# A change to a kernel

A Trainium2 kernel in Tile. Each change is traced through the code before it is run; then its result is given, and at the end why.

## The inputs

From the reference program:

~~~python
D_MODEL = 1024
BATCH = 1
SEQ = 512
DEPTH = 1
POOL_WINDOWS = (2, 4, 8, 16)
POOL_GROUPS = 4
POOL_GROUP_DIM = 128
POOL_WIDTH = POOL_GROUPS * POOL_GROUP_DIM
ATTN_HEADS = 8
ATTN_HEAD_DIM = 128
ATTN_WIDTH = ATTN_HEADS * ATTN_HEAD_DIM
KV_DIM = ATTN_HEAD_DIM
IDX_HEADS = 4
IDX_DIM = 64
TOPK_MAX = 256
Q_BLOCK = 128
N_BUCKETS = 32
MAX_DISTANCE = 128
N_MEM = 256
MEM_HEADS = 4
MEM_HEAD_DIM = 128
MEM_WIDTH = MEM_HEADS * MEM_HEAD_DIM
D_FF = -(-8 * D_MODEL // (3 * 256)) * 256
EPS = 1e-6
IN_SPLITS = (POOL_WIDTH, ATTN_WIDTH, KV_DIM, KV_DIM, IDX_HEADS * IDX_DIM, IDX_DIM, IDX_HEADS, D_MODEL, D_MODEL)
IN_WIDTH = sum(IN_SPLITS)
DEPTH_2 = 2
HEAD_DIM = 64
ATTN_WIDTH_2 = D_MODEL
N_Q_HEADS = ATTN_WIDTH_2 // HEAD_DIM
N_KV_HEADS = N_Q_HEADS // 4
Q_PER_KV = N_Q_HEADS // N_KV_HEADS
KV_WIDTH = N_KV_HEADS * HEAD_DIM
WINDOW = 128
ATTN_BLOCK = 128
D_INNER = D_MODEL
SSM_HEAD_DIM = 64
N_SSM_HEADS = D_INNER // SSM_HEAD_DIM
N_SSM_GROUPS = 2
D_STATE = 128
def setup_inputs(seed=0):
    out = dict(first_inputs(seed))
    for name, value in second_inputs(seed + 1).items():
        if name != "x":
            out[name + "_2"] = value
    return out
def setup_inputs(seed=0):
    import zlib
    import numpy as np
    out = dict(_drawn_inputs(seed))
    spreads = {}
    factors = {'norm_mix_post': 3.158,
     'pool_scale': 2.955,
     'norm_mem_pre': 3.69,
     'norm_mem_post': 3.562,
     'norm_ffn_pre': 3.335,
     'norm_ffn_post': 4.828,
     'conv_b_2': 7.653,
     'd_skip_2': 3.964,
     'ssm_norm_w_2': 24.552,
     'sinks_2': 4.912}
    for name, (base, spread) in spreads.items():
        noise = np.random.default_rng([zlib.crc32(name.encode()), seed]).standard_normal(out[name].shape)
        drawn = base * np.exp(spread * noise) if base else spread * noise
        out[name] = __import__('jax').numpy.asarray(drawn.astype(out[name].dtype))
    for name, factor in factors.items():
        out[name] = (out[name] * factor).astype(out[name].dtype)
    return out
~~~

## The kernel

This version passes the check below. Parts that the changes do not touch are left out, as marked.

~~~python
import math
from contextlib import ExitStack
import numpy as np
import concourse.bass as bass
from concourse import mybir
F32 = mybir.dt.float32
F32R = mybir.dt.float32r
AF = mybir.ActivationFunctionType
ALU = mybir.AluOpType
P = 128
S = 512
D = 1024
KD = D // P
NEG = -1.0e30
D_FF = 2816
KF = D_FF // P
ALPHA = 4.0 ** 0.25
SLOPES = [2.0 ** (-0.5 * h) for h in range(1, 17)]
VEC = {}
def _vec_layout():
    off = 0
    for name, n in (
# ... lines 23 to 32 left out
NVEC = _vec_layout()
TAIL = {"mix": 4, "ffn": 4, "l0": 5, "l1": 3}
class Unit:
    def __init__(self, tiles):
        self.tiles = tiles
    def __getitem__(self, idx):
        c = idx[1]
        o = c.start // S
        return self.tiles[o][:, c.start - o * S : c.stop - o * S]
class Kern:
    SLOTS = {"G": 34, "R": 34, "acc": 2, "sq": 2, "ht": 2, "rs": 2}
    HALVES = (slice(0, 256), slice(256, 512))
    def __init__(self, ctx, tc, aps):
        self.ctx, self.tc, self.nc, self.a = ctx, tc, tc.nc, aps
        pool = lambda name, **kw: ctx.enter_context(tc.tile_pool(name=name, **kw))
        self.cp = pool("const", bufs=1)
        self.wp = pool("wts", bufs=3)
        self.rp = pool("acts", bufs=1)
        self.sp = pool("small", bufs=1)
        self.pp = pool("psum", bufs=1, space=bass.MemoryType.PSUM)
        self.dp = pool("scratch", bufs=1, space=bass.MemoryType.DRAM)
        self.n = 0
        self.head = None
    def nm(self, s):
        self.n += 1
        return f"{s}_{self.n}"
    def f(self, tag, dt=F32):
        return self.rp.tile([P, S], dt, tag=tag, bufs=self.SLOTS[tag], name=self.nm(tag))
    def r(self, tag):
        return self.f(tag, F32R)
    def s(self, tag, shape, bufs=1, dt=F32):
        return self.sp.tile(list(shape), dt, tag=tag, bufs=bufs, name=self.nm(tag))
    def ps(self, tag="mm"):
        return self.pp.tile([P, S], F32, tag=tag, bufs={"mm": 4, "lg": 2, "tr": 2}[tag], name=self.nm("ps" + tag))
    def col(self, name, j):
        off, n = VEC[name]
        return self.vec[:, off + j : off + j + 1]
    def weights(self, src, n=1024):
        nc = self.nc
        raw = self.wp.tile([P, 1024], F32, tag="wraw", bufs=3, name=self.nm("wraw"))
        nc.sync.dma_start(raw[:, :n], src)
        hi = self.wp.tile([P, 1024], F32R, tag="whi", bufs=3, name=self.nm("whi"))
        lo = self.wp.tile([P, 1024], F32R, tag="wlo", bufs=3, name=self.nm("wlo"))
        nc.scalar.copy(hi[:, :n], raw[:, :n])
        nc.vector.tensor_tensor(lo[:, :n], raw[:, :n], hi[:, :n].bitcast(F32), ALU.subtract)
        return hi, lo
    def held(self, src, tag, n=1024):
        nc = self.nc
        raw = self.wp.tile([P, 1024], F32, tag="wraw", bufs=3, name=self.nm("wraw"))
        nc.sync.dma_start(raw[:, :n], src)
        his, los = [], []
        for o in range(0, n, S):
            w = min(S, n - o)
            hi, lo = self.r(tag), self.r(tag)
            self.split(raw[:, o : o + w], hi[:, :w], lo[:, :w])
            his.append(hi)
            los.append(lo)
        return Unit(his), Unit(los)
    def split(self, src, hi, lo, scale=None):
        nc = self.nc
        if scale is None:
            nc.scalar.copy(hi, src)
            nc.vector.tensor_tensor(lo, src, hi.bitcast(F32), ALU.subtract)
        else:
            nc.scalar.activation(hi, src, AF.Copy, scale=scale)
            nc.vector.scalar_tensor_tensor(lo, src, scale, hi.bitcast(F32), ALU.mult, ALU.subtract)
    def pair(self, src, tag, scale=None, w=S):
        hi, lo = self.r(tag), self.r(tag)
        self.split(src[:, :w], hi[:, :w], lo[:, :w], scale)
        return hi, lo
    def mm3(self, out, w, xs, m=P, start=True, stop=True, woff=0):
        nc = self.nc
        whi, wlo = w
        n = len(xs)
        for k, (xh, xl) in enumerate(xs):
            c = slice(woff + k * m, woff + (k + 1) * m)
            nc.tensor.matmul(out, whi[:, c], xh, start=start and k == 0, stop=False)
            nc.tensor.matmul(out, whi[:, c], xl, start=False, stop=False)
        self.begin()
        for k, (xh, xl) in enumerate(xs):
            c = slice(woff + k * m, woff + (k + 1) * m)
            nc.tensor.matmul(out, wlo[:, c], xh, start=False, stop=stop and k == n - 1)
    def begin(self):
        if self.head is not None:
            self.pending, self.head = self.head, None
            self.pump(1)
    def units_by_k(self, units, xs, c, each=lambda k: None):
        nc = self.nc
        outs = []
        for i in range(len(units)):
            if i % 2 == 0:
                bank = self.ps()
            outs.append(bank[:, 256 * (i % 2) : 256 * (i % 2) + 256])
        n = len(xs)
        for k, (xh, xl) in enumerate(xs):
            cc = slice(k * P, (k + 1) * P)
            for i, (o, (whi, wlo)) in enumerate(zip(outs, units)):
                nc.tensor.matmul(o, whi[:, cc], xh[:, c], start=k == 0 and i % 2 == 0, stop=False, skip_group_check=True)
                nc.tensor.matmul(o, whi[:, cc], xl[:, c], start=False, stop=False, skip_group_check=True)
                nc.tensor.matmul(o, wlo[:, cc], xh[:, c], start=False, stop=k == n - 1, skip_group_check=True)
            if k == 1:
                self.begin()
            elif k > 1:
                self.pump(1)
            each(k)
        return outs
    def proj(self, src, xs, n=1024, m=P, cols=slice(0, S), w=None):
        w = w or self.weights(src, n)
        pt = self.ps()
        xs = [(a[:, cols], b[:, cols]) for a, b in xs]
        o = pt[:m, : xs[0][0].shape[1]]
        self.mm3(o, w, xs, m)
        return o
    def sumsq(self, src, acc, first, eng=None):
        nc = self.nc
        if first:
            self.last_sq = nc.scalar.activation(acc, src, AF.Square)
        else:
            t = self.f("sq")[:, : acc.shape[1]]
            self.last_sq = nc.scalar.activation(t, src, AF.Square)
            (eng or nc.gpsimd).tensor_tensor(acc, acc, t, ALU.add)
    def rstd(self, rs, acc, eps, scale=1.0):
        nc = self.nc
        pt = self.ps("tr")[:, : acc.shape[1]]
        nc.tensor.matmul(pt, self.ones, acc, start=True, stop=True)
        self.inv_sqrt(rs, pt, acc, eps, scale)
    def tanh(self, out, src, scale=1.0):
        self.ln_set = False
        self.nc.scalar.activation(out, src, AF.Tanh, scale=scale)
# ... lines 162 to 175 left out
        nc.scalar.activation(rs, rs, AF.Exp, scale=-0.5)
# ... lines 177 to 183 left out
        def half(c):
            for k in range(KD):
                self.sumsq(self.x[k][:, c], acc[:, c], k == 0, nc.vector)
            self.rstd(rs[:, c], acc[:, c], 1e-6)
            yield 1
            for k in range(KD):
                t = self.f("ht")[:, c]
                nc.vector.scalar_tensor_tensor(t, self.x[k][:, c], self.col(gname, k), rs[:, c], ALU.mult, ALU.mult)
                self.split(t, h[k][0][:, c], h[k][1][:, c])
                yield 1
        return half
    def pairs(self, tag, n=KD):
        return [(self.r(tag), self.r(tag)) for _ in range(n)]
    def pre_scale(self, gname, h, rows=False):
        nc = self.nc
        acc = self.f("acc")
        rs = self.s("rt", (P, 4), 2) if rows else self.f("G")
        def each(k, c, x):
            g = self.col(gname, k)
            hi, lo = (t[:, c] for t in h[k])
            nc.scalar.activation(hi, x, AF.Copy, scale=g)
            nc.vector.scalar_tensor_tensor(lo, x, g, hi.bitcast(F32), ALU.mult, ALU.subtract)
            self.sumsq(x, acc[:, c], k == 0, nc.vector)
        def end(c):
            if not rows:
                return self.rstd(rs[:, c], acc[:, c], 1e-6)
            pt = self.ps("tr")[:, :2]
            for i in range(2):
                nc.tensor.matmul(pt[:, i : i + 1], acc[:, c][:, i * P : (i + 1) * P], self.ones[:, :1], start=True, stop=True)
            b = c.start // P
            self.inv_sqrt(rs[:, b : b + 2], pt, self.s("ru", (P, 2), 2), 1e-6)
        return each, end, rs
    def pump(self, n=99):
        for _ in range(n):
            if next(self.pending, None) is None:
                break
    def tail(self, load, mm, use, chain, n, hold=False):
        full = slice(0, S)
        a, b = self.HALVES
        steps = [(j, full) for j in range(KD - n)] + [(j, a) for j in range(KD - n, KD)]
        steps += [(j, b) for j in range(KD - n, KD)]
        ws = {}
# ... lines 226 to 240 left out
    def post_norm(self, gname, eps, otag, src, each, end=None, late=4):
        nc = self.nc
        acc, rs = self.f("acc"), self.f("rs")
        os_ = [self.f(otag) for _ in range(KD)]
        def use(j, c, pt):
            nc.scalar.activation(os_[j][:, c], pt, AF.Copy, scale=self.col(gname, j))
            self.sumsq(pt, acc[:, c], j == 0, nc.vector if j >= late else None)
        def chain(c):
            self.rstd(rs[:, c], acc[:, c], eps)
            yield 1
            for k in range(KD):
                t, x = os_[k][:, c], src(k, c)
                nc.vector.tensor_tensor(t, t, rs[:, c], ALU.mult)
                nc.vector.tensor_tensor(x, x, t, ALU.add)
                each(k, c, x)
                if k < KD - 1:
                    yield 1
            if end is not None:
                end(c)
            yield 1
        return use, chain
    def load_x(self):
        xs = []
        for k in range(KD):
            t = self.f("G")
            self.nc.sync.dma_start(t, self.a["xT"][k])
            xs.append(t)
        return xs
    def load(self, name, shape, eng=None, tag=None):
        t = self.cp.tile(list(shape), F32, tag=tag or name, name=name)
        (eng or self.nc.scalar).dma_start(t, self.a[name])
        return t
    def consts(self):
        nc, a = self.nc, self.a
        self.ln_set = True
        nc.scalar.preload_act_table_set("natural_log_exp_and_others")
        self.vec = self.load("vecs", [P, NVEC])
        self.ones = self.cp.tile([P, P], F32, tag="ones", name="ones")
        nc.vector.memset(self.ones, 1.0 / D)
        self.epst = {}
        for i, v in enumerate((1e-6, 4e-6, 1e-5, 4e-5)):
            t = self.cp.tile([P, 1], F32, tag=f"eps{i}", name=f"eps{i}")
            nc.vector.memset(t, v)
            self.epst[v] = t
    def consts2(self):
        eng = self.nc.sync
        self.ident = self.load("ident", [P, P], eng)
        self.cmask = self.load("cmask", [P, P], eng)
        self.invc = self.load("invc", [P, 64], eng)
    def bias_tables(self):
        nc, a = self.nc, self.a
        tab = self.load("table", [32, 8])
        self.v1 = self.dp.tile([8, 640], F32, tag="t1", name="t1")
        self.tv = self.dp.tile([8, P, 640], F32, tag="ts", name="ts")
# ... lines 295 to 302 left out
    def bias_rows(self, i):
        rows = slice(32 * i, 32 * i + 32)
        dst = self.tv[:, rows, :].rearrange("h p c -> p h c")
        self.nc.sync.dma_start(dst, self.v1[:, :].unsqueeze(0).broadcast_to([32, 8, 640]))
    def toeplitz(self, h):
        t = self.f("G")
        sap = self.tv[:, :, :]
        self.nc.scalar.dma_start(t, bass.AP(tensor=sap.tensor, offset=sap.offset + 127 + 640 * P * h, ap=[[639, P], [1, S]]))
        return t
    def topk_scores(self, i, qi, ki, wtok):
        nc = self.nc
        N = (i + 1) * P
# ... lines 315 to 331 left out
    def topk_mask(self, score):
        nc = self.nc
        N = score.shape[1]
# ... lines 335 to 354 left out
    def softmax_rows(self, pt, pr):
        nc = self.nc
        st = self.s("st", (P, 4), 8)
        mx, nm, sm, rc = (st[:, j : j + 1] for j in range(4))
        nc.vector.tensor_tensor_reduce(pr, pt, pr, 1.0, -3.0e38, ALU.add, ALU.max, mx)
        nc.vector.tensor_scalar(nm, mx, -1.0, None, ALU.mult)
        nc.scalar.activation(pr, pr, AF.Exp, bias=nm, accum_out=sm)
        nc.vector.reciprocal(rc, sm)
        nc.vector.tensor_scalar(pr, pr, rc, None, ALU.mult)
    def mixer(self):
        nc, a = self.nc, self.a
        h = self.h
        W = iter(range(32))
        unit = lambda: self.proj(a["w_in"][next(W)], h)
        first = [(self.ps(), 68, self.weights(a["w_idx"], 8 * 68))]
# ... lines 370 to 379 left out
        pt = first[0][0]
        kh, kl = self.r("R"), self.r("R")
# ... lines 382 to 397 left out
        def pool_out(g):
            pt = self.ps()
            self.mm3(pt, pwt, [pooled[g]], woff=g * P)
            t = self.f("ht")
            nc.scalar.activation(t, pt, AF.Copy, scale=self.col("pool_scale", g))
            mixed.append(self.pair(t, "R"))
# ... lines 404 to 427 left out
        pt = unit()
# ... lines 429 to 449 left out
        def logits(hd):
            tb = self.toeplitz(hd)
            prs = {}
            qh, ql = qs[hd]
            for blocks in ((2,), (0, 1), (3,)):
                bank, pts, o = self.ps("lg"), [], 0
                for i in blocks:
                    N = (i + 1) * P
                    pt = bank[:, o : o + N]
                    q = slice(i * P, N)
                    for n, (l, r) in enumerate(((qh, k[0]), (qh, k[1]), (ql, k[0]))):
                        nc.tensor.matmul(pt, l[:, q], r[:, :N], start=n == 0, stop=n == 2)
                    pts.append(pt)
                    o += N
                for i, pt in zip(blocks, pts):
                    pr = self.f("G")[:, : pt.shape[1]]
                    nc.gpsimd.tensor_tensor(pr, tb[:, 384 - P * i :], self.cmask if i == 0 else masks[i], ALU.add)
                    self.softmax_rows(pt, pr)
                    prs[i] = pr
            return prs
        def transposed(prs):
            pts = {}
            for kts in ((0,), (1, 3), (2,)):
                ptt = self.ps("tr")
                w = 0
                for kt in kts:
                    for i in range(kt, 4):
                        nc.tensor.transpose(ptt[:, w : w + P], prs[i][:, kt * P : (kt + 1) * P], self.ident)
                        w += P
                th, tl = self.pair(ptt, "G", w=w)
                w = 0
                for kt in kts:
                    n = S - kt * P
                    pts[kt] = th[:, w : w + n], tl[:, w : w + n]
                    w += n
            return pts
        def values(pts):
            pos = self.ps("mm")
            for kt in range(4):
                th, tl = pts[kt]
                ks = slice(kt * P, (kt + 1) * P)
                o = pos[:, kt * P :]
                nc.tensor.matmul(o, v[0][:, ks], th, start=kt == 0, stop=False, skip_group_check=True)
                nc.tensor.matmul(o, v[0][:, ks], tl, start=False, stop=False, skip_group_check=True)
                nc.tensor.matmul(o, v[1][:, ks], th, start=False, stop=kt == 3, skip_group_check=True)
            return self.pair(pos, "R")
        att, prs = [], None
        for hd in range(9):
# ... lines 498 to 517 left out
        def load(j):
            w = self.weights(a["w_out"][j]) if j < KD - TAIL["mix"] else self.held(a["w_out"][j], "GR"[j % 2])
            if j == 7:
                self.x = self.load_x()
            return w
        use, chain = self.post_norm("norm_mix_post", 4e-6, "R", lambda k, c: self.x[k][:, c], each, end, late=5)
        self.tail(load, lambda j, w, c: self.proj(None, merged, cols=c, w=w), use, chain, TAIL["mix"], True)
    def mem_kv(self):
        nc, a = self.nc, self.a
        self.spill = self.dp.tile([8, P, S], F32, tag="spill", name="spill")
        acc, rs = self.f("acc")[:, :256], self.f("rs")[:, :256]
        ms, pks = [], []
        def load_mem(j):
            t = self.f("R")
            nc.sync.dma_start(t, a["memT"][j])
            ms.extend((t[:, :256], t[:, 256:]))
        def square(k):
            t = self.f("R")[:, :256]
            nc.gpsimd.tensor_tensor(t if k else acc, ms[k], ms[k], ALU.mult)
            if k:
                nc.gpsimd.tensor_tensor(acc, acc, t, ALU.add)
        def raw(src):
            t = self.wp.tile([P, 1024], F32, tag="wraw", bufs=3, name=self.nm("wraw"))
            nc.sync.dma_start(t, src)
            return t
        A, B = self.HALVES
# ... lines 544 to 579 left out
        def key(j):
            t = self.f("ht")[:, :256]
            nc.vector.scalar_tensor_tensor(t, pks[j], P ** -0.5, rs, ALU.mult, ALU.mult)
            k = self.r("R")
            self.split(t, k[:, :256], k[:, 256:])
            nc.scalar.dma_start(self.spill[j], k.bitcast(F32))
# ... lines 586 to 604 left out
    def memory(self):
        nc, a = self.nc, self.a
        h, rs = self.h, self.rs
        A, B = self.HALVES
        q, att = self.pairs("G", 4), self.pairs("R", 4)
        ws = [self.weights(a["w_q_mem"][j]) for j in range(3)]
# ... lines 611 to 616 left out
        def queries(c, each=lambda k: None):
            for j, pt in enumerate(self.units_by_k(ws, h, c, each)):
                self.split(pt, q[j][0][:, c], q[j][1][:, c])
        def logits(hd, c):
            kh, kl = mk[hd]
            qh, ql = q[hd]
            bank = self.ps("lg")
            for i in range(2):
                qq = slice(c.start + i * P, c.start + i * P + P)
                for n, (l, r) in enumerate(((qh, kh), (qh, kl), (ql, kh))):
                    nc.tensor.matmul(bank[:, 256 * i : 256 * i + 256], l[:, qq], r[:, :256], start=n == 0, stop=n == 2)
            st = self.s("st4", (P, 20), 2)
            mx, nm, sm, rc = (st[:, 2 * i : 2 * i + 2] for i in range(4))
            pr = self.f("R")
            nc.vector.tensor_reduce(mx, bank.rearrange("p (b k) -> p b k", b=2), mybir.AxisListType.X, ALU.max)
            r = rs[:, c.start // P : c.start // P + 2]
            nc.vector.scalar_tensor_tensor(nm, mx, -1.0, r, ALU.mult, ALU.mult)
            parts = [pr[:, 256 * i : 256 * i + 256] for i in range(2)]
            for i, p in enumerate(parts):
                nc.scalar.activation(p, bank[:, 256 * i : 256 * i + 256], AF.Exp, bias=nm[:, i : i + 1], scale=r[:, i : i + 1], accum_out=sm[:, i : i + 1])
            nc.vector.reciprocal(rc, sm)
            for i, p in enumerate(parts):
                (nc.vector if i else nc.gpsimd).tensor_scalar(p, p, rc[:, i : i + 1], 1.0, ALU.mult, ALU.mult)
            return parts
        def values(hd, c, prs):
            ptt = self.ps("tr")
            for kt in range(2):
                for i in range(2):
                    nc.tensor.transpose(ptt[:, (2 * kt + i) * P : (2 * kt + i + 1) * P], prs[i][:, kt * P : (kt + 1) * P], self.ident)
            th, tl = self.r("ht"), self.r("sq")
            self.split(ptt, th, tl)
            pos = self.ps("mm")[:, :256]
            for kt in range(2):
                k = slice(256 * kt, 256 * kt + 256)
                vh, vl = (t[:, hd * P : (hd + 1) * P] for t in mv[kt])
                nc.tensor.matmul(pos, vh, th[:, k], start=kt == 0, stop=False)
                nc.tensor.matmul(pos, vh, tl[:, k], start=False, stop=False)
                nc.tensor.matmul(pos, vl, th[:, k], start=False, stop=kt == 1)
            self.split(pos, att[hd][0][:, c], att[hd][1][:, c])
        self.h = self.pairs("G")
        scale, end, self.rs = self.pre_scale("norm_ffn_pre", self.h)
        self.xd = self.dp.tile([KD, P, S], F32, tag="xd", name="xd")
        def each(k, c, x):
            scale(k, c, x)
            nc.scalar.dma_start(self.xd[k][:, c], x)
        def out(j, c):
            o = self.ps()[:, :256]
            self.mm3(o, wo[j // 2], [(x[:, c], y[:, c]) for x, y in att], woff=512 * (j % 2))
            use(j, c, o)
        use, chain = self.post_norm("norm_mem_post", 1e-6, "R", lambda k, c: self.x[k][:, c], each, end)
        queries(A)
        pa, pb = [logits(j, A) for j in range(4)], []
        self.pump()
        for i in range(4, 8):
            nc.sync.dma_start(kv[i].bitcast(F32), self.spill[i])
        wo = [self.held(a["w_o_mem"][0], "G")]
        queries(B, lambda k: values(k // 2, A, pa[k // 2]) if k % 2 else None)
        wo += [self.weights(a["w_o_mem"][1]), self.weights(a["w_o_mem"][2])]
        for j in range(8):
            if j == 4:
                wo.append(self.weights(a["w_o_mem"][3]))
            out(j, A)
            if j < 4:
                pb.append(logits(j, B))
        for j in range(4):
            values(j, B, pb[j])
            if j == 0:
                self.head = chain(A)
                self.begin()
        for j in range(8):
            self.pump(1)
# ... lines 688 to 690 left out
    def ffn(self):
# ... lines 692 to 694 left out
        def gate(fb, c, g, pg=None):
            pg = self.proj(a["w_gate"][fb], h) if pg is None else pg
            nc.vector.tensor_tensor(g, pg, self.rs[:, c], ALU.mult)
            t = self.f("sq")[:, c]
            self.tanh(t, g, scale=0.5)
            nc.vector.scalar_tensor_tensor(g, t, 1.0, g, ALU.add, ALU.mult)
        def up(fb, c, g, pu=None):
            pu = self.proj(a["w_up"][fb], h) if pu is None else pu
            y = self.f("sq")[:, c]
            nc.vector.tensor_tensor(y, pu, self.rs[:, c], ALU.mult)
            nc.vector.tensor_tensor(y, y, g, ALU.mult)
            self.split(y, hid[fb][0][:, c], hid[fb][1][:, c], 0.5)
        full = slice(0, S)
        hid += self.pairs("R", 2)
        g = [self.f("ht") for _ in range(2)]
        first = [self.weights(z) for z in (a["w_gate"][0], a["w_up"][0], a["w_gate"][1])]
        first.append(self.held(a["w_up"][1], "R"))
        for c in self.HALVES:
            for i, pt in enumerate(self.units_by_k(first, h, c)):
                (up if i % 2 else gate)(i // 2, c, g[i // 2][:, c], pt)
            self.pump()
        for fb in range(2, KF):
            hid += self.pairs("R" if fb < 17 else "G", 1)
            g = self.f("ht")
            gate(fb, full, g)
            up(fb, full, g)
        def load(j):
            return [self.weights(a["w_down"][j][:, c * P : min(c + 8, KF) * P], min(8, KF - c) * P) for c in (0, 8, 16)]
        def mm(j, w, cols):
            pt = self.ps()[:, : cols.stop - cols.start]
            for i, c in enumerate((0, 8, 16)):
                self.mm3(pt, w[i], [(x[:, cols], y[:, cols]) for x, y in hid[c : c + 8]], start=i == 0, stop=i == 2)
            return pt
        def src(k, c):
            t = self.s("w256", (P, 256), 9)
            nc.scalar.dma_start(t, self.xd[k][:, c])
            return t
        self.h = self.pairs("G")
        use, chain = self.post_norm("norm_ffn_post", 1e-6, "G", src,
                                    lambda k, c, t: self.split(t, self.h[k][0][:, c], self.h[k][1][:, c]))
        self.tail(load, mm, use, chain, TAIL["ffn"])
    def l2_consts(self):
        nc, a = self.nc, self.a
        self.tril = self.load("tril", [P, P], nc.sync, "cmask")
        self.dist = self.load("dist", [P, 256], nc.sync)
        self.sinks = self.load("sinks", [P, 32], nc.sync)
        self.small = self.load("small16", [16, 4], nc.sync)
        sel = self.load("sel", [48, 16], nc.sync)
        self.sel = self.cp.tile([48, 16], F32R, tag="selr", name="selr")
        nc.vector.tensor_copy(self.sel, sel)
    def hybrid(self, L):
        nc, a = self.nc, self.a
        W = a["w_in2"][L]
# ... lines 748 to 751 left out
        cw0, _ = VEC[f"conv_w{L}"]
        cwh = self.s("cwh", (P, 60))
        nc.vector.tensor_scalar(cwh, self.vec[:, cw0 : cw0 + 60], 0.5, None, ALU.mult)
        def conv(j, tag):
            y, o = self.f("ht"), self.f(tag)
            cw = lambda w: cwh[:, w * 12 + j : w * 12 + j + 1]
            pt = self.proj(W[4 + j], h)
            nc.scalar.activation(y, pt, AF.Identity, scale=cw(3), bias=cwh[:, 48 + j : 49 + j])
            for s in (1, 2, 3):
                nc.vector.scalar_tensor_tensor(y[:, s:], pt[:, : S - s], cw(3 - s), y[:, s:], ALU.mult, ALU.add)
            th = self.f("sq")
            self.tanh(th, y)
            nc.vector.scalar_tensor_tensor(o, th, 1.0, y, ALU.add, ALU.mult)
            return o
        def silu(t, pz):
            self.tanh(t, pz, scale=0.5)
            nc.vector.scalar_tensor_tensor(t, t, 1.0, pz, ALU.add, ALU.mult)
# ... lines 769 to 774 left out
        first = [self.weights(W[24 + j]) for j in range(3)]
        first.append(self.held(W[27], "R"))
        zs = [self.f("R") for _ in range(4)]
# ... lines 778 to 781 left out
        pt = self.ps("lg")[:48]
# ... lines 783 to 787 left out
        BC = [conv(8 + j, "R") for j in range(4)]
        nc.scalar.activation(e, xr, AF.Abs)
        nc.scalar.activation(e, e, AF.Exp, scale=-1.0)
# ... lines 791 to 803 left out
        nc.vector.memset(ahl.bitcast(F32), 0.0)
        self.split(acs, ahl[0:16, :], ahl[32:48, :])
        B, C = BC[:2], BC[2:]
        ptd = self.ps("tr")
        for c in range(4):
            cc = slice(c * P, (c + 1) * P)
            nc.tensor.transpose(ptd[:, c * 16 : c * 16 + 16], dtf[:, cc], self.ident[:16, :16])
            nc.tensor.transpose(ptd[:, 64 + c * 16 : 80 + c * 16], acs[:, cc], self.ident[:16, :16])
        dtt = self.s("dtt", (P, 128))
        nc.vector.tensor_copy(dtt, ptd[:, :128])
        dtok, atok = dtt[:, :64], dtt[:, 64:]
        pl = self.ps("tr")
        nc.tensor.matmul(pl[:, :64], self.ident[:, P - 1 :].broadcast_to([P, P]), atok, start=True, stop=True)
        cdec = self.s("cdec", (P, 64))
        nc.scalar.activation(cdec, pl[:, :64], AF.Exp)
        dend = self.s("dend", (P, 64))
        nc.vector.tensor_tensor(dend, pl[:, :64], atok, ALU.subtract)
        nc.scalar.activation(dend, dend, AF.Exp)
        nc.vector.tensor_tensor(dend, dend, dtok, ALU.mult)
        xs = [conv(0, "G"), conv(1, "G")]
        cb = []
        for g in range(2):
            pt = self.ps("lg")
            for c in range(4):
                cc = slice(c * P, (c + 1) * P)
                nc.tensor.matmul(pt[:, cc], B[g][:, cc], C[g][:, cc], start=True, stop=True)
            t = self.f("R")
            t3, p3 = (z.rearrange("p (c l) -> p c l", l=P) for z in (t, pt))
# ... lines 832 to 848 left out
        def tokens(g):
            for c in range(4):
                cc = slice(c * P, (c + 1) * P)
                ptx = self.ps("tr")
                for j in range(4):
                    nc.tensor.transpose(ptx[:, j * P : (j + 1) * P], xs[4 * g + j][:, cc], self.ident)
                xdt[g, c] = self.f("G")
                o = c * 16 + 8 * g
                nc.vector.tensor_tensor(d3(xdt[g, c]), d3(ptx), bc(dtok, o), ALU.mult)
                if c == 3:
                    break
                xe = self.f("ht")
                nc.vector.tensor_tensor(d3(xe), d3(ptx), bc(dend, o), ALU.mult)
                pst = self.ps("lg")
                nc.tensor.matmul(pst, bt[c][:, g * P : (g + 1) * P], xe, start=True, stop=True)
                prev = self.f("R")
                if c == 0:
                    nc.scalar.copy(prev, pst)
                else:
                    nc.vector.tensor_tensor(d3(prev), d3(prevs[g, c - 1]), bc(cdec, o), ALU.mult)
                    nc.vector.tensor_tensor(prev, prev, pst, ALU.add)
                prevs[g, c] = prev
        for j in range(2, 4):
            xs.append(conv(j, "G"))
        xs.append(conv(4, "G"))
        tokens(0)
        def decay(j):
            ee = self.f("R")
            dfs = []
            for e_ in range(2):
                hd = 2 * j + e_
                pb = self.ps("lg")
                nc.tensor.matmul(pb, self.sel[:, hd : hd + 1].broadcast_to([48, P]), ahl, start=True, stop=True)
                df = self.f("R")
                for c in range(4):
                    cc = slice(c * P, (c + 1) * P)
                    nc.scalar.activation(df[:, cc], pb[:, cc], AF.Relu, bias=atok[:, c * 16 + hd : c * 16 + hd + 1], scale=-1.0)
                rows = slice(64 * e_, 64 * e_ + 64)
                nc.scalar.activation(ee[rows, P:], pb[rows, P:], AF.Exp)
                nc.scalar.activation(df, df, AF.Exp, scale=-1.0)
                (nc.vector if e_ else nc.gpsimd).tensor_tensor(df, df, cb[hd // 8], ALU.mult)
                dfs.append(df)
            return dfs, ee
        def heads(j, ws, ee):
            g = j // 4
            pyd = self.ps("tr")
            for c in range(4):
                cc = slice(c * P, (c + 1) * P)
                for e_ in range(2):
                    hd = (2 * j + e_) % 8
                    nc.tensor.matmul(pyd[64 * e_ : 64 * e_ + 64, cc], xdt[g, c][:, hd * 64 : hd * 64 + 64], ws[e_][:, cc],
                                     start=c == 0, stop=c == 3, skip_group_check=True)
            pyo = self.ps("tr")
            for c in range(1, 4):
                cc = slice(c * P, (c + 1) * P)
                o = (j % 4) * P
                nc.tensor.matmul(pyo[:, cc], prevs[g, c - 1][:, o : o + P], C[g][:, cc], start=c == 1, stop=c == 3, skip_group_check=True)
            y = xs[j]
            nc.vector.scalar_tensor_tensor(y, y, self.col(f"d_skip{L}", j), pyd, ALU.mult, ALU.add)
            nc.vector.tensor_tensor(ee[:, P:], ee[:, P:], pyo[:, P:], ALU.mult)
            nc.vector.tensor_tensor(y[:, P:], y[:, P:], ee[:, P:], ALU.add)
        def gated_norm(g, acc):
            rs = self.f("rs")
            self.rstd(rs, acc, 4e-5, 2.0)
            for i in range(4 * g, 4 * g + 4):
                t = self.f("ht")
                nc.vector.scalar_tensor_tensor(t, xs[i], self.col(f"ssm_norm{L}", i), rs, ALU.mult, ALU.mult)
                cat[8 + i] = self.pair(t, "R")
        cat = [None] * 16
        accs = []
        ws = decay(0)
        for j in range(8):
            g = j // 4
            if j < 3:
                xs.append(conv(5 + j, "G"))
            elif j < 7:
                zs.append(self.f("R"))
                silu(zs[-1], self.proj(W[25 + j], h))
            nxt = decay(j + 1) if j < 7 else None
            if j == 3:
                tokens(1)
            heads(j, *ws)
            ws = nxt
            y = xs[j]
            nc.vector.tensor_tensor(y, y, zs[j], ALU.mult)
            if j == 6:
                gated_norm(0, accs[0])
            if j % 4 == 0:
                accs.append(self.f("acc"))
            self.sumsq(y, accs[-1], j % 4 == 0)
        top, bot = slice(0, 64), slice(64, P)
        kt = []
        for j in range(2):
            pt = self.proj(W[j], h)
            ks = [[self.r("G") for _ in range(2)] for _ in range(2)]
            for (kh, kl), r, o in zip(ks, (top, bot), (bot, top)):
                self.split(pt[r], kh[r], kl[r], 0.125)
                for t in (kh, kl):
                    nc.gpsimd.tensor_copy(t[o], t[r].bitcast(F32))
            kt.append(ks)
        vs = [self.f("G") for _ in range(2)]
        pv = [self.ps("mm") for _ in range(2)]
        for c in range(2):
            wh, wl = self.weights(W[2 + c])
            for t in range(4):
                o = pv[t // 2][:, 256 * (t % 2) : 256 * (t % 2) + 256]
                tt = slice(t * P, (t + 1) * P)
                for kk in range(4):
                    k = 4 * c + kk
                    ws = slice(256 * kk, 256 * kk + 256)
                    st = k == 0 and t % 2 == 0
                    nc.tensor.matmul(o, h[k][0][:, tt], wh[:, ws], start=st, stop=False, skip_group_check=True)
                    nc.tensor.matmul(o, h[k][0][:, tt], wl[:, ws], start=False, stop=False, skip_group_check=True)
                    nc.tensor.matmul(o, h[k][1][:, tt], wh[:, ws], start=False, stop=k == 7, skip_group_check=True)
        for v, pt in zip(vs, pv):
            nc.scalar.copy(v, pt)
        gated_norm(1, accs[1])
        def scores(t, q):
            j, e_ = divmod(t, 2)
            kh, kl = kt[j // 4][e_]
            head = (2 * (j // 4) + e_) * 4 + j % 4
            sink = self.sinks[:, 16 * L + head : 16 * L + head + 1]
            al = self.s("w256", (P, 256), 9)
            nc.gpsimd.tensor_scalar(al, self.dist, -SLOPES[head], 1.0, ALU.mult, ALU.mult)
            st = self.s("st4", (P, 20), 2)
            mx, nm, sm, rc, es = (st[:, 4 * i : 4 * i + 4] for i in range(5))
            pts, prs = [], []
            for b in range(4):
                qq = slice(b * P, (b + 1) * P)
                lo_ = max(0, b - 1) * P
                n = (b + 1) * P - lo_
                kk = slice(lo_, lo_ + n)
                if b % 2 == 0:
                    bank = self.ps("lg")
                pt = bank[:, 256 * (b % 2) : 256 * (b % 2) + n]
                nc.tensor.matmul(pt, q[e_][:, qq], kh[:, kk], start=True, stop=False)
                nc.tensor.matmul(pt, q[e_][:, qq], kl[:, kk], start=False, stop=True)
                pts.append(pt)
            for b, pt in enumerate(pts):
                n = pt.shape[1]
                pr = self.s("w256", (P, 256), 9)[:, :n]
                nc.vector.tensor_tensor_reduce(pr, pt, al[:, 256 - n :], 1.0, sink, ALU.add, ALU.max, mx[:, b : b + 1])
                prs.append(pr)
            nc.vector.tensor_scalar(nm, mx, -1.0, None, ALU.mult)
            for b in range(4):
                nc.scalar.activation(prs[b], prs[b], AF.Exp, bias=nm[:, b : b + 1], accum_out=sm[:, b : b + 1])
            nc.scalar.activation(es, nm, AF.Exp, bias=sink)
            nc.vector.tensor_tensor(sm, sm, es, ALU.add)
            nc.vector.reciprocal(rc, sm)
            for b in range(4):
                (nc.gpsimd if b % 2 else nc.vector).tensor_scalar(prs[b], prs[b], rc[:, b : b + 1], 1.0, ALU.mult, ALU.mult)
            return prs
        def transposed(prs):
            pts = []
            for half in range(2):
                ptt = self.ps("tr")
                w = 0
                for kb in (2 * half, 2 * half + 1):
                    for b in (kb, kb + 1):
                        if b > 3:
                            continue
                        src = prs[b][:, P:] if (b == kb and b > 0) else prs[b][:, :P]
                        nc.tensor.transpose(ptt[:, w : w + P], src, self.ident)
                        w += P
                pt = self.f("sq" if half else "ht")[:, :w]
                nc.scalar.copy(pt, ptt[:, :w])
                pts.append(pt)
            return pts
        def values(j, pts):
            pos = self.ps("mm")
            for kb in range(4):
                for e_ in range(2):
                    pt = pts[e_][kb // 2]
                    pt = pt[:, 256 * (kb % 2) : min(256 * (kb % 2) + 256, pt.shape[1])]
                    c = 256 * (kb % 2) + 64 * (2 * (j // 4) + e_)
                    nc.tensor.matmul(pos[64 * e_ : 64 * e_ + 64, kb * P : kb * P + pt.shape[1]], vs[kb // 2][:, c : c + 64], pt,
                                     start=kb == 0, stop=kb == 3, skip_group_check=True)
            return pos
        def queries(j):
            pt = self.proj(W[16 + j], h)
            qs = [self.r("G") for _ in range(2)]
            for t, r, o in zip(qs, (top, bot), (bot, top)):
                self.split(pt[r], t[r], t[o])
            return qs
        q = queries(0)
        gate, pts = {}, {}
        prs = None
        for t in range(17):
            j, e_ = divmod(t, 2)
            nxt = scores(t, q) if t < 16 else None
            if t:
                pts[t - 1] = transposed(prs)
            if e_ == 1:
                pz = self.proj(W[32 + j], h)
                g = gate[j] = self.f("R")
                self.tanh(g, pz, scale=0.5)
                nc.vector.scalar_tensor_tensor(g, g, 1.0, pz, ALU.add, ALU.mult)
                if j < 7:
                    q = qn
            elif j < 7:
                qn = queries(j + 1)
            if e_ == 0 and t:
                i = j - 1
                pos = values(i, (pts[2 * i], pts[2 * i + 1]))
                nc.vector.tensor_tensor(gate[i], gate[i], pos, ALU.mult)
                cat[i] = self.pair(gate[i], "R", 0.5)
            prs = nxt
        order = list(range(8, 16)) + list(range(8))
        acc, acc2, rs = self.f("acc"), self.f("acc"), self.f("rs")
        vs = [self.f("G") for _ in range(KD)]
        if L == 0:
            self.h = self.pairs("G")
        def load(j):
            return [self.weights(a["w_out2"][L][j][:, i * 1024 : i * 1024 + 1024]) for i in range(2)]
        def mm(j, w, c):
            pt = self.ps()[:, : c.stop - c.start]
            for i in range(2):
                xs_ = [(cat[q][0][:, c], cat[q][1][:, c]) for q in order[8 * i : 8 * i + 8]]
                self.mm3(pt, w[i], xs_, start=i == 0, stop=i == 1)
            return pt
        def use(j, c, pt):
            v = vs[j][:, c]
            nc.vector.scalar_tensor_tensor(v, h[j][0][:, c].bitcast(F32), ALPHA, pt, ALU.mult, ALU.add)
            nc.vector.scalar_tensor_tensor(v, h[j][1][:, c].bitcast(F32), ALPHA, v, ALU.mult, ALU.add)
            eng = nc.vector if j >= KD - 1 - L else nc.gpsimd
            if j == 0:
                eng.tensor_copy(acc[:, c], v)
            else:
                eng.tensor_tensor(acc[:, c], acc[:, c], v, ALU.add)
            self.sumsq(v, acc2[:, c], j == 0, eng)
# ... lines 1079 to 1113 left out
def build(tc, aps):
    with ExitStack() as ctx:
        ctx.enter_context(tc.manual_schedule(engines={mybir.EngineType.SP}))
        k = Kern(ctx, tc, aps)
        k.consts()
        k.mem_kv()
        k.mixer()
        k.l2_consts()
        k.memory()
        k.ffn()
        k.hybrid(0)
        k.hybrid(1)
        k.begin()
        k.pump()
def _units(w):
    K, M = w.shape
    return np.ascontiguousarray(
        w.reshape(K // P, P, M // P, P).transpose(2, 1, 0, 3).reshape(M // P, P, K))
def _rows(w, n):
    K, M = w.shape
    return np.ascontiguousarray(
        w.reshape(K // P // n, n, P, M).transpose(0, 2, 1, 3).reshape(K // P // n, P, n * M))
# ... lines 1136 to 1161 left out
def layout(inp):
    A = {k: np.asarray(v) for k, v in inp.items()}
# ... lines 1164 to 1188 left out
        q, k, v, za, zs, xbc, dt = np.split(w, np.cumsum([1024, 256, 256, 1024, 1024, 1536]), axis=1)
        w2.append(np.concatenate([_units(k), _rows(v, 4), _units(xbc), _units(q[:, perm]), _units(zs), _units(za[:, perm])]))
        wdt.append(_rows(dt, KD)[0])
        wo = A["w_out_2"][l]
# ... lines 1193 to 1209 left out
def kernel(**inputs):
# ... lines 1211 to 1215 left out
    aps = {n: nc.dram_tensor(n, a.shape, mybir.dt.from_np(a.dtype), kind="ExternalInput").ap() for n, a in arrays.items()}
    aps["out"] = nc.dram_tensor("out", (KD, P, S), F32, kind="ExternalOutput").ap()
# ... lines 1218 to 1223 left out
~~~

## The check

Each version is built for the chip and then run in the instruction-level simulator with its race detector on. The run must end, and the outputs must be finite and agree with the reference within bounds. A version can fail by a data race, a semaphore race, a deadlock, NaN or inf, wrong values, a read of memory that it has not written, or a refusal by the build. The simulator fills memory that was never written with NaN and refuses most reads of bytes that still belong to an earlier tile. Tile gives a tile its slot at its first write; tiles of one tag take their slots in the order in which the code first writes them, while other ready work may be reordered; a deadlock over slots is found when the kernel is built.

## Change 1, to the kernel above

~~~diff
--- before.py
+++ after.py
@@ -53,6 +53,7 @@
         self.dp = pool("scratch", bufs=1, space=bass.MemoryType.DRAM)
         self.n = 0
         self.head = None
+        self.piece = 2 * S
     def nm(self, s):
         self.n += 1
         return f"{s}_{self.n}"
@@ -74,7 +75,9 @@
         hi = self.wp.tile([P, 1024], F32R, tag="whi", bufs=3, name=self.nm("whi"))
         lo = self.wp.tile([P, 1024], F32R, tag="wlo", bufs=3, name=self.nm("wlo"))
         nc.scalar.copy(hi[:, :n], raw[:, :n])
-        nc.vector.tensor_tensor(lo[:, :n], raw[:, :n], hi[:, :n].bitcast(F32), ALU.subtract)
+        for o in range(0, n, self.piece):
+            c = slice(o, min(o + self.piece, n))
+            nc.vector.tensor_tensor(lo[:, c], raw[:, c], hi[:, c].bitcast(F32), ALU.subtract)
         return hi, lo
     def held(self, src, tag, n=1024):
         nc = self.nc
@@ -636,7 +639,7 @@
                 nc.scalar.activation(p, bank[:, 256 * i : 256 * i + 256], AF.Exp, bias=nm[:, i : i + 1], scale=r[:, i : i + 1], accum_out=sm[:, i : i + 1])
             nc.vector.reciprocal(rc, sm)
             for i, p in enumerate(parts):
-                (nc.vector if i else nc.gpsimd).tensor_scalar(p, p, rc[:, i : i + 1], 1.0, ALU.mult, ALU.mult)
+                nc.vector.tensor_scalar(p, p, rc[:, i : i + 1], 1.0, ALU.mult, ALU.mult)
             return parts
         def values(hd, c, prs):
             ptt = self.ps("tr")
@@ -658,7 +661,7 @@
         self.xd = self.dp.tile([KD, P, S], F32, tag="xd", name="xd")
         def each(k, c, x):
             scale(k, c, x)
-            nc.scalar.dma_start(self.xd[k][:, c], x)
+            nc.sync.dma_start(self.xd[k][:, c], x)
         def out(j, c):
             o = self.ps()[:, :256]
             self.mm3(o, wo[j // 2], [(x[:, c], y[:, c]) for x, y in att], woff=512 * (j % 2))
@@ -671,13 +674,12 @@
             nc.sync.dma_start(kv[i].bitcast(F32), self.spill[i])
         wo = [self.held(a["w_o_mem"][0], "G")]
         queries(B, lambda k: values(k // 2, A, pa[k // 2]) if k % 2 else None)
-        wo += [self.weights(a["w_o_mem"][1]), self.weights(a["w_o_mem"][2])]
+        wo += [self.held(a["w_o_mem"][j], "R") for j in (1, 2, 3)]
         for j in range(8):
-            if j == 4:
-                wo.append(self.weights(a["w_o_mem"][3]))
             out(j, A)
             if j < 4:
                 pb.append(logits(j, B))
+        self.ahead = [self.weights(z) for z in (a["w_gate"][0], a["w_up"][0], a["w_gate"][1])]
         for j in range(4):
             values(j, B, pb[j])
             if j == 0:
@@ -707,8 +709,7 @@
         full = slice(0, S)
         hid += self.pairs("R", 2)
         g = [self.f("ht") for _ in range(2)]
-        first = [self.weights(z) for z in (a["w_gate"][0], a["w_up"][0], a["w_gate"][1])]
-        first.append(self.held(a["w_up"][1], "R"))
+        first = self.ahead + [self.held(a["w_up"][1], "R")]
         for c in self.HALVES:
             for i, pt in enumerate(self.units_by_k(first, h, c)):
                 (up if i % 2 else gate)(i // 2, c, g[i // 2][:, c], pt)
@@ -727,7 +728,7 @@
             return pt
         def src(k, c):
             t = self.s("w256", (P, 256), 9)
-            nc.scalar.dma_start(t, self.xd[k][:, c])
+            nc.sync.dma_start(t, self.xd[k][:, c])
             return t
         self.h = self.pairs("G")
         use, chain = self.post_norm("norm_ffn_post", 1e-6, "G", src,
@@ -812,6 +813,8 @@
         dtt = self.s("dtt", (P, 128))
         nc.vector.tensor_copy(dtt, ptd[:, :128])
         dtok, atok = dtt[:, :64], dtt[:, 64:]
+        ntok = self.s("ntok", (P, 64))
+        nc.vector.tensor_scalar(ntok, ptd[:, 64:128], -1.0, None, ALU.mult)
         pl = self.ps("tr")
         nc.tensor.matmul(pl[:, :64], self.ident[:, P - 1 :].broadcast_to([P, P]), atok, start=True, stop=True)
         cdec = self.s("cdec", (P, 64))
@@ -872,6 +875,8 @@
             xs.append(conv(j, "G"))
         xs.append(conv(4, "G"))
         tokens(0)
+        for j in range(5, 7):
+            xs.append(conv(j, "G"))
         def decay(j):
             ee = self.f("R")
             dfs = []
@@ -882,11 +887,10 @@
                 df = self.f("R")
                 for c in range(4):
                     cc = slice(c * P, (c + 1) * P)
-                    nc.scalar.activation(df[:, cc], pb[:, cc], AF.Relu, bias=atok[:, c * 16 + hd : c * 16 + hd + 1], scale=-1.0)
+                    nc.scalar.activation(df[:, cc], pb[:, cc], AF.Exp, bias=ntok[:, c * 16 + hd : c * 16 + hd + 1])
                 rows = slice(64 * e_, 64 * e_ + 64)
                 nc.scalar.activation(ee[rows, P:], pb[rows, P:], AF.Exp)
-                nc.scalar.activation(df, df, AF.Exp, scale=-1.0)
-                (nc.vector if e_ else nc.gpsimd).tensor_tensor(df, df, cb[hd // 8], ALU.mult)
+                nc.vector.scalar_tensor_tensor(df, df, 1.0, cb[hd // 8], ALU.min, ALU.mult)
                 dfs.append(df)
             return dfs, ee
         def heads(j, ws, ee):
@@ -914,16 +918,48 @@
                 t = self.f("ht")
                 nc.vector.scalar_tensor_tensor(t, xs[i], self.col(f"ssm_norm{L}", i), rs, ALU.mult, ALU.mult)
                 cat[8 + i] = self.pair(t, "R")
+        top, bot = slice(0, 64), slice(64, P)
+        kt = []
+        def keys(j):
+            pt = self.proj(W[j], h)
+            ks = [[self.r("G") for _ in range(2)] for _ in range(2)]
+            for (kh, kl), r, o in zip(ks, (top, bot), (bot, top)):
+                self.split(pt[r], kh[r], kl[r], 0.125)
+                for t in (kh, kl):
+                    nc.sync.dma_start(t[o], t[r])
+            return ks
+        def token_values():
+            vs = [self.f("G") for _ in range(2)]
+            pv = [self.ps("mm") for _ in range(2)]
+            for c in range(2):
+                wh, wl = self.weights(W[2 + c])
+                for t in range(4):
+                    o = pv[t // 2][:, 256 * (t % 2) : 256 * (t % 2) + 256]
+                    tt = slice(t * P, (t + 1) * P)
+                    for kk in range(4):
+                        k = 4 * c + kk
+                        ws = slice(256 * kk, 256 * kk + 256)
+                        st = k == 0 and t % 2 == 0
+                        nc.tensor.matmul(o, h[k][0][:, tt], wh[:, ws], start=st, stop=False, skip_group_check=True)
+                        nc.tensor.matmul(o, h[k][0][:, tt], wl[:, ws], start=False, stop=False, skip_group_check=True)
+                        nc.tensor.matmul(o, h[k][1][:, tt], wh[:, ws], start=False, stop=k == 7, skip_group_check=True)
+            for v, pt in zip(vs, pv):
+                nc.scalar.copy(v, pt)
+            return vs
         cat = [None] * 16
         accs = []
         ws = decay(0)
         for j in range(8):
             g = j // 4
-            if j < 3:
-                xs.append(conv(5 + j, "G"))
-            elif j < 7:
+            if j == 0:
+                xs.append(conv(7, "G"))
+            elif j < 5:
                 zs.append(self.f("R"))
-                silu(zs[-1], self.proj(W[25 + j], h))
+                silu(zs[-1], self.proj(W[27 + j], h))
+            elif j == 5:
+                vs = token_values()
+            else:
+                kt.append(keys(j - 6))
             nxt = decay(j + 1) if j < 7 else None
             if j == 3:
                 tokens(1)
@@ -936,32 +972,6 @@
             if j % 4 == 0:
                 accs.append(self.f("acc"))
             self.sumsq(y, accs[-1], j % 4 == 0)
-        top, bot = slice(0, 64), slice(64, P)
-        kt = []
-        for j in range(2):
-            pt = self.proj(W[j], h)
-            ks = [[self.r("G") for _ in range(2)] for _ in range(2)]
-            for (kh, kl), r, o in zip(ks, (top, bot), (bot, top)):
-                self.split(pt[r], kh[r], kl[r], 0.125)
-                for t in (kh, kl):
-                    nc.gpsimd.tensor_copy(t[o], t[r].bitcast(F32))
-            kt.append(ks)
-        vs = [self.f("G") for _ in range(2)]
-        pv = [self.ps("mm") for _ in range(2)]
-        for c in range(2):
-            wh, wl = self.weights(W[2 + c])
-            for t in range(4):
-                o = pv[t // 2][:, 256 * (t % 2) : 256 * (t % 2) + 256]
-                tt = slice(t * P, (t + 1) * P)
-                for kk in range(4):
-                    k = 4 * c + kk
-                    ws = slice(256 * kk, 256 * kk + 256)
-                    st = k == 0 and t % 2 == 0
-                    nc.tensor.matmul(o, h[k][0][:, tt], wh[:, ws], start=st, stop=False, skip_group_check=True)
-                    nc.tensor.matmul(o, h[k][0][:, tt], wl[:, ws], start=False, stop=False, skip_group_check=True)
-                    nc.tensor.matmul(o, h[k][1][:, tt], wh[:, ws], start=False, stop=k == 7, skip_group_check=True)
-        for v, pt in zip(vs, pv):
-            nc.scalar.copy(v, pt)
         gated_norm(1, accs[1])
         def scores(t, q):
             j, e_ = divmod(t, 2)
@@ -996,7 +1006,7 @@
             nc.vector.tensor_tensor(sm, sm, es, ALU.add)
             nc.vector.reciprocal(rc, sm)
             for b in range(4):
-                (nc.gpsimd if b % 2 else nc.vector).tensor_scalar(prs[b], prs[b], rc[:, b : b + 1], 1.0, ALU.mult, ALU.mult)
+                nc.vector.tensor_scalar(prs[b], prs[b], rc[:, b : b + 1], 1.0, ALU.mult, ALU.mult)
             return prs
         def transposed(prs):
             pts = []
@@ -1030,6 +1040,7 @@
             for t, r, o in zip(qs, (top, bot), (bot, top)):
                 self.split(pt[r], t[r], t[o])
             return qs
+        self.piece = S
         q = queries(0)
         gate, pts = {}, {}
         prs = None
@@ -1053,6 +1064,7 @@
                 nc.vector.tensor_tensor(gate[i], gate[i], pos, ALU.mult)
                 cat[i] = self.pair(gate[i], "R", 0.5)
             prs = nxt
+        self.piece = 2 * S
         order = list(range(8, 16)) + list(range(8))
         acc, acc2, rs = self.f("acc"), self.f("acc"), self.f("rs")
         vs = [self.f("G") for _ in range(KD)]
~~~

### Trace

1. Hunks in order.
- `__init__`: adds `self.piece = 2 * S` (1024).
- `weights`: the subtraction into `lo` (tag "wlo") runs in pieces of `self.piece`.
- `memory.logits`: both halves of `pr` are scaled on the vector engine.
- `memory.each`: the store to `xd` moves from the scalar queue to sync.
- `memory`: `w_o_mem` 1, 2 and 3 are held in tag "R"; `self.ahead` takes three `weights` triples.
- `ffn`: `first` starts from `self.ahead`.
- `ffn.src`: the load from `xd` moves to sync.
- `hybrid`: new small tile `ntok` (P, 64), read from PSUM tile `ptd`, columns 64 to 127.
- `hybrid`: conv 5 and 6 come before `decay`.
- `decay`: Relu and Exp become one Exp with bias `ntok`, then `min` 1.0 and multiply.
- `hybrid`: `keys` and `token_values` become functions called at j = 5, 6, 7. The half copies inside `keys` become sync DMAs.
- `scores`: all four scalings are on vector. `self.piece` is 512 around the attention loop, then 1024.

2. `weights`. With n = 1024 and piece = 1024 there is one trip, slice(0, 1024). With n = 544 (`w_idx`), slice(0, 544). With piece = 512 there are two trips, 0..512 and 512..1024. Every column below n is written, and readers stay below n. `self.piece` is set in `__init__`, before the first `weights`. This closes on `min(o + self.piece, n)`.

3. Scalings. `tensor_scalar(p, p, rc[:, i:i+1], 1.0, ALU.mult, ALU.mult)` has SBUF operands only and was already issued on vector for i = 1. Each writes its own `p`, and `reciprocal(rc, sm)` precedes it as a tracked dependency. Nothing changes in value.

4. `xd`. The write is `nc.sync.dma_start(self.xd[k][:, c], x)` and the read is `nc.sync.dma_start(t, self.xd[k][:, c])`. Are they ordered, now that both are on one queue? The Trainium skill's DMA page says that one queue does not order a read after a write. The order has to come from a completion wait, and `xd` is a Tile-owned DRAM tile, so the write-then-read dependency is tracked and waited for. Both sides are F32, so neither transfer casts.

5. Held `w_o_mem`. For n = 1024, `held` takes two hi and two lo tiles per unit: three units take 12 slots of "R" out of 34. `att` takes 8, `os_` takes 8, and `pa` takes 4, which is 32. `pb` adds 4 more, which is 36, while the four `pa` tiles are free once `queries(B)` has run `values` for A at k = 1, 3, 5, 7. That leaves 12 + 8 + 8 + 4 = 32, plus whatever `mk` and `mv` hold. Where those lie is in left-out lines, so a slot cycle can be neither shown nor excluded. A slot cycle would be met when the schedule is made, after all instructions have been traced.

6. `self.ahead`. Three "wraw", "whi" and "wlo" slots are filled with gate 0, up 0 and gate 1. The following code, `values(j, B, pb[j])`, takes no `weights`. `held(a["w_up"][1], "R")` takes a "wraw" slot, free once the split of ahead's first raw tile is done. `first` keeps its order gate, up, gate, up, so `(up if i % 2 else gate)` still matches. The left-out lines 688 to 694 are not judged.

7. `hybrid`, indices. `xs` starts with conv 0 and 1, then 2, 3, 4, now 5, 6, and at j = 0 conv 7. `tokens(1)` at j = 3 reads `xs[4..7]`, all present. Before, `silu` used W[25+j] for j = 3..6, giving W[28..31]; now W[27+j] for j = 1..4 gives W[28..31]. `zs[4]` is appended at j = 1 and read at j = 4. `kt` gets `keys(0)` at j = 6 and `keys(1)` at j = 7. `vs` is bound at j = 5, and its first reader, `values`, is later. Names are sound.

8. `ntok`. It is vector reading PSUM and writing SBUF, one PSUM input, 64 columns that the four transposes of `acs` wrote. 256 bytes per partition is small growth.

9. `decay`. Before: exp(-max(0, atok - pb)) = exp(min(0, pb - atok)). Now: min(exp(pb - atok), 1), the same function. In the part above the diagonal, pb - atok is positive. Could Exp overflow there? Above about 88 it gives inf, and `min` with 1.0 returns 1. The sizes of `acs` come from left-out lines, so whether an inf appears on the way stays open. It would not reach the output, and it could only be met in the run.

10. `keys`. The tiles are `ks = [[self.r("G") for _ in range(2)] for _ in range(2)]`, and `r` returns `self.f(tag, F32R)`. For e_ = 0, r = top (partitions 0..63) and o = bot (64..127). The split writes `kh[r]` and `kl[r]`, and then the new line is `nc.sync.dma_start(t[o], t[r])`. Source and destination are disjoint partitions of one tile, with shapes [64, 512] both, so bounds and overlap are in order.

11. Is that DMA legal in dtype? Neither side carries `.bitcast(F32)`, so both are float32r. The Trainium skill's DMA page (DMA: Bandwidth & Descriptors) says that a float32r source is read as float32, so a float32r destination always counts as a cast, that casting during a DMA belongs to the GpSimd-issued software path only, and that this split is enforced at build time. `nc.sync` issues on the hardware path. The equal dtypes of the two sides do not help, because the rule names precisely this case.

12. Do other printed DMAs with F32R tiles test the rule? `nc.scalar.dma_start(self.spill[j], k.bitcast(F32))` and `nc.sync.dma_start(kv[i].bitcast(F32), self.spill[i])` both cast the view to F32 first. The removed line `nc.gpsimd.tensor_copy(t[o], t[r].bitcast(F32))` wrote F32R from a compute engine, where rounding is allowed. The new DMA is the only printed one whose destination is F32R. It is reached on the straight path: `hybrid(0)`, j = 6, first half, `t = kh`.

13. `token_values`. The body is the removed block unchanged: two "mm" banks, start only at k = 0 for even t, so each bank's bits are cleared once. Between the call and its copies no other "mm" tile is taken.

14. Ranking. The float32r DMA on the sync queue is certain and independent of schedule; it is met while the instructions are being created. The slot question of step 5 would come after it in the build, and the possible inf of step 9 only in the run. The forecast is a refusal by the build at `nc.sync.dma_start(t[o], t[r])`.

Verdict before the run: the build refuses it (chance of passing: 8 in 100).

### Result

The version was refused by the build.

~~~text
ValueError: only gpsimd can initiate dmas that cast (dtypes that differ, or float32r to float32r), but attempted to cast in_=AP(tensor=Tile(name='G_1756_9302', shape=VecI64([128, 512]), dtype=dt.float32r, base_partition=0, manual_sbuf_range=None, manual_base_name=None, donated_from=None), offset=0, ap=[[512, 64], [1, 512]], const_val=None, runtime_checks=(), dep_tracking_offset=None) to out=AP(tensor=Tile(name='G_1756_9302', shape=VecI64([128, 512]), dtype=dt.float32r, base_partition=0, manual_sbuf_range=None, manual_base_name=None, donated_from=None), offset=32768, ap=[[512, 64], [1, 512]], const_val=None, runtime_checks=(), dep_tracking_offset=None)
  line 1231, in kernel: build(tc, aps)
  line 1136, in build: k.hybrid(0)
  line 962, in hybrid: kt.append(keys(j - 6))
  line 929, in keys: nc.sync.dma_start(t[o], t[r])
~~~

## Trying a fix

Step 11 found this fault: the message's "float32r to float32r" DMA is the first `nc.sync.dma_start(t[o], t[r])` in `keys`, with offset 32768 for partition 64. The repair must give both sides a plain F32 view of the same bytes; no other printed DMA needs it.

~~~diff
--- before.py
+++ after.py
@@ -927,5 +927,5 @@
                 self.split(pt[r], kh[r], kl[r], 0.125)
                 for t in (kh, kl):
-                    nc.sync.dma_start(t[o], t[r])
+                    nc.sync.dma_start(t[o].bitcast(F32), t[r].bitcast(F32))
             return ks
         def token_values():
~~~

Both views are F32, so the copy no longer casts, and it moves the bits that `split` already rounded. The same view already serves the loads into `kv`. In "G", `keys(1)` meets 16 tiles of `h`, 4 of `xs`, 4 of `xdt`, 2 of `vs` and 4 earlier keys: 34 with its own, exactly the slots, if left-out lines hold none. The "R" count in `memory` and a possible inf before `min` remain the main risks. Chance of passing: 77 in 100.

The patched version produced NaN or inf.

~~~text
NonfiniteError: dt.float32@pslg_1646_8683_set:[[512, 128], [1, 128]]_acted has 4119 nonfinite elements, 25.140380859375%
~~~

### A second try, on top of the first

The build now passes, so the first fault is gone and one it hid shows, left open in step 9. The message names a "pslg" tile, 128 partitions by 128 columns, with 4119 of 16384 activation results nonfinite. That shape is `pb[:, cc]` in `decay`, where `AF.Exp` takes pb - atok through `bias=ntok`. Above the diagonal that difference is positive, and beyond about 88 Exp gives inf; 4119 is about half of the 8128 places there. The later `min` with 1.0 would restore 1, but the activation's own result is already refused. The change set this off by replacing Relu with a late `min`. A repair must limit the exponent to 0 before Exp. A vector add of `ntok` with `min` 0.0 does so and keeps a single Exp per element.

~~~diff
--- before.py
+++ after.py
@@ -888,5 +888,6 @@
                 for c in range(4):
                     cc = slice(c * P, (c + 1) * P)
-                    nc.scalar.activation(df[:, cc], pb[:, cc], AF.Exp, bias=ntok[:, c * 16 + hd : c * 16 + hd + 1])
+                    nc.vector.tensor_scalar(df[:, cc], pb[:, cc], ntok[:, c * 16 + hd : c * 16 + hd + 1], 0.0, ALU.add, ALU.min)
+                nc.scalar.activation(df, df, AF.Exp)
                 rows = slice(64 * e_, 64 * e_ + 64)
                 nc.scalar.activation(ee[rows, P:], pb[rows, P:], AF.Exp)
~~~

Every exponent is now at most 0, so Exp stays between 0 and 1 and the later `min` with 1.0 changes nothing. The four slices write all 512 columns of `df` before Exp reads them. Vector and scalar both read `pb`, which Tile orders within the bank, and no tile is added. The remaining risk is a fault later in the run: the schedule was accepted, but the moved key copies and final values are still untested. Chance of passing: 86 in 100.

The patched version passed the check.

The run confirms both edits together under the check, with no chip run; no hunk of change 1 was run alone. The patch cures both faults and gives up `decay`'s Exp straight from PSUM: a vector pass now precedes it, and "min" 1.0 is redundant. "Above the diagonal" is false for the tile: the places where the token of `pb` comes before that of `atok` lie below the diagonal; that the difference is positive there rests on left-out lines. "must limit the exponent to 0" is too strict: while the later `min` stays, any bound from 0 up to short of overflow would do. The first try's "must give both sides a plain F32 view" is too strict as well: the build's message lets GpSimd issue a DMA that casts, and the removed compute copy was accepted.

## Why change 1 failed

The Trainium skill's DMA page decides the first fault: a float32r destination always counts as a cast, and a DMA that casts has to come from GpSimd. The removed copy was a compute instruction, which that rule does not touch.

The second fault has its own rule: the check refuses a nonfinite activation result, even where a later `min` replaces it. Before the change, Relu bounded the exponent before Exp. By the printed code `min` keeps the inf out of the output, so no wrong output is shown: the second edit removes an intermediate inf that the check refuses.

On a chip. The build refuses this version, so no program exists and nothing reaches a chip.

The trace in hindsight. The forecast of a refusal by the build was right, and steps 10 to 12 decided it.

Step 5 could not close the "R" slots because lines are left out. The patched version keeps those held tiles and passes, so no slot deadlock arises there.

Step 9 asked the right question and left it open. Its function is the same in exact arithmetic, and `min` does return 1 for inf, but the first try's run met the inf at the activation itself and refused it. An intermediate result that does not reach the output is therefore still judged. The step's "above the diagonal" does not fit the tile, where partitions hold the token of `atok` and columns that of `pb`: the affected places lie below its diagonal.

Step 4's "now that both are on one queue" wrongly suggests that this is new: before the change both transfers were on the scalar queue. Its answer, that the tracked dependency orders them, does not depend on that.

To carry over. When a DMA on the sync or scalar queue is added, or replaces a compute-engine copy, check the dtype of both sides: a float32r destination counts as a cast even from a float32r source, and a float32 view of both gives a plain byte copy. When a clamp moves from before Exp to after it, check whether Exp itself can overflow.
